# A change to a kernel

A Trainium2 kernel in Tile. Each change is traced through the code before it is run; then its result is given, and at the end why.

## The inputs

From the reference program:

~~~python
D_MODEL = 1024
BATCH = 1
SEQ = 256
DEPTH = 1
DEC_BATCH = 1
DEC_SEQ = 1024
PAST_LEN = 128
MLA_HEADS = 16
QK_NOPE = 64
QK_ROPE = 32
V_DIM = 64
Q_LORA = 384
KV_LORA = 256
ROPE_THETA = 10000.0
DIL_CONFIGS = ((128, 1), (512, 4), (2048, 16))
DIL_HEADS_PER_GROUP = 4
DIL_HEADS = DIL_HEADS_PER_GROUP * len(DIL_CONFIGS)
DIL_HEAD_DIM = 64
D_FF = 2816
CONV_WIDTH = 3
Q_BLOCK = 128
EPS = 1e-6
IN_SPLITS = (Q_LORA, KV_LORA, QK_ROPE, 3 * DIL_HEADS * DIL_HEAD_DIM, D_MODEL, D_MODEL)
IN_COLS = Q_LORA + KV_LORA + QK_ROPE + 3 * DIL_HEADS * DIL_HEAD_DIM + 2 * D_MODEL
kernel_name = 'hybrid_mla_dilated_convffn_adaln_encoder'
_drawn_inputs = setup_inputs
def setup_inputs(seed: int = 0) -> dict:
    key = jax.random.key(seed)
    ks = jax.random.split(key, 24)
    f32 = jnp.float32
    def nrm(k, shape, fan_in):
        return jax.random.normal(k, shape, f32) * (fan_in ** -0.5)
    def gain(k, shape):
        return 1.0 + 0.05 * jax.random.normal(k, shape, f32)
    L = DEPTH
    return {
        'x_prompt': jax.random.normal(ks[0], (BATCH, SEQ, D_MODEL), f32),
        'x_sample': jax.random.normal(ks[1], (DEC_BATCH, DEC_SEQ, D_MODEL), f32),
        'c_prompt': jax.random.normal(ks[2], (BATCH, D_MODEL), f32),
        'c_sample': jax.random.normal(ks[3], (DEC_BATCH, D_MODEL), f32),
        'ada_w': nrm(ks[4], (L, D_MODEL, 6 * D_MODEL), D_MODEL),
        'ada_b': 0.02 * jax.random.normal(ks[5], (L, 6 * D_MODEL), f32),
        'norm1_g': gain(ks[6], (L, D_MODEL)),
        'w_in': nrm(ks[7], (L, D_MODEL, IN_COLS), D_MODEL),
        'q_norm_g': gain(ks[8], (L, Q_LORA)),
        'kv_norm_g': gain(ks[9], (L, KV_LORA)),
        'w_uq': nrm(ks[10], (L, Q_LORA, MLA_HEADS * (QK_NOPE + QK_ROPE)), Q_LORA),
        'w_ukv': nrm(ks[11], (L, KV_LORA, MLA_HEADS * (QK_NOPE + V_DIM)), KV_LORA),
        'p_a': nrm(ks[12], (L, MLA_HEADS * V_DIM, D_MODEL), MLA_HEADS * V_DIM),
        'p_b': nrm(ks[13], (L, DIL_HEADS_PER_GROUP * DIL_HEAD_DIM, D_MODEL), DIL_HEADS_PER_GROUP * DIL_HEAD_DIM),
        'w_out': nrm(ks[14], (L, D_MODEL, D_MODEL), D_MODEL),
        'norm2_g': gain(ks[15], (L, D_MODEL)),
        'w_up': nrm(ks[16], (L, D_MODEL, 2 * D_FF), D_MODEL),
        'conv_w': nrm(ks[17], (L, CONV_WIDTH, D_FF), CONV_WIDTH),
        'conv_b': 0.02 * jax.random.normal(ks[18], (L, D_FF), f32),
        'w_down': nrm(ks[19], (L, D_FF, D_MODEL), D_FF),
        'normf_g': gain(ks[20], (D_MODEL,)),
    }
def setup_inputs(seed=0):
    import zlib
    import numpy as np
    out = dict(_drawn_inputs(seed))
    spreads = {}
    factors = {'norm1_g': 2.966, 'q_norm_g': 8.0, 'kv_norm_g': 6.303, 'conv_b': 6.439, 'norm2_g': 3.683}
    for name, (base, spread) in spreads.items():
        noise = np.random.default_rng([zlib.crc32(name.encode()), seed]).standard_normal(out[name].shape)
        drawn = base * np.exp(spread * noise) if base else spread * noise
        out[name] = __import__('jax').numpy.asarray(drawn.astype(out[name].dtype))
    for name, factor in factors.items():
        out[name] = (out[name] * factor).astype(out[name].dtype)
    return out
~~~

## The kernel

This version passes the check below. Parts that the changes do not touch are left out, as marked.

~~~python
from contextlib import ExitStack
import concourse.bass as bass
import concourse.tile as tile
from concourse import mybir
from concourse.masks import make_identity
from concourse._compat import with_exitstack
F32 = mybir.dt.float32
F32R = mybir.dt.float32r
AF = mybir.ActivationFunctionType
ALU = mybir.AluOpType
AX = mybir.AxisListType
PSUM = bass.MemoryType.PSUM
P = 128
D = 1024
KD = D // P
SS = 1024
SP = 256
T = SS + SP
NT = T // P
NS = SS // P
CH = ((0, 512), (512, 512), (1024, 256))
REQ = (0, 0, 1)
EPS = 1e-6
QLR, KVL = 384, 256
NH = 16
DFF = 2816
NF = DFF // P
OFF_KV = QLR
OFF_KR = QLR + KVL
OFF_D = OFF_KR + 32
OFF_GA = OFF_D + 2304
OFF_GB = OFF_GA + D
STEP_S = (1, 4, 8)
STEP_P = (1, 2, 2)
MSCALE = 96 ** -0.5
# ... lines 36 to 45 left out
):
# ... lines 47 to 49 left out
    def mk(pool, shape, dt=F32, tag=None, bufs=None):
        count[0] += 1
        kw = {}
        if bufs is not None:
            kw["bufs"] = bufs
        return pool.tile(shape, dt, name=f"{tag or 't'}_{count[0]}", tag=tag or f"u{count[0]}", **kw)
    def open_pool(name, side=None, space=None):
        kw = dict(space=space) if space is not None else dict(side=side)
        cm = tc.tile_pool(name=name, bufs=1, reuse_waits="tile", **kw)
        return cm, cm.__enter__()
    def close_pool(cm):
        cm[0].__exit__(None, None, None)
    def f32(ap):
        return ap.bitcast(F32)
    def dve_tt(out, a, b, op):
        nc.vector.tensor_tensor(out=out, in0=a, in1=b, op=op)
    def pool_tt(out, a, b, op):
        nc.gpsimd.tensor_tensor(out=out, in0=a, in1=b, op=op)
    def sub_dve(out, a, h):
        dve_tt(out, a, f32(h), ALU.subtract)
    def sub_pool(out, a, h):
        pool_tt(out, a, f32(h), ALU.subtract)
    def mm3(ps, wh, wl, xh, xl):
        n = len(wh)
        for k in range(n):
            nc.tensor.matmul(ps, lhsT=wh[k], rhs=xh[k], start=(k == 0), stop=False)
            nc.tensor.matmul(ps, lhsT=wh[k], rhs=xl[k], start=False, stop=False)
        for k in range(n):
            nc.tensor.matmul(ps, lhsT=wl[k], rhs=xh[k], start=False, stop=(k == n - 1))
    const = ctx.enter_context(tc.tile_pool(name="const", bufs=1, side="left"))
    dram = ctx.enter_context(tc.tile_pool(name="dram", bufs=1, space=bass.MemoryType.DRAM))
# ... lines 81 to 90 left out
    gt_d = dram.tile([2, KD, 2, P], F32, name="gt_d")
    ga_d = dram.tile([KD, P, T], F32, name="ga_d")
    mb_d = dram.tile([KD, P, T], F32, name="mb_d")
    st_d = dram.tile([2, 3, 2, 2, T], F32, name="st_d")
    wt_d = dram.tile([2, 3, 2, T], F32, name="wt_d")
    kr_d = dram.tile([2, 33, T], F32R, name="kr_d")
    v_d = dram.tile([KD, P, NT, 2, 2, 64], F32R, name="v_d")
    m_d = dram.tile([NH, T], F32R, name="m_d")
    qr_d = dram.tile([2, 4 * P, T], F32R, name="qr_d")
    oa_d = dram.tile([KD, P, T], F32, name="oa_d")
    z_d = dram.tile([KD, 2, T], F32, name="z_d")
    rz_d = dram.tile([KD, 2, T], F32, name="rz_d")
    x2_d = dram.tile([NT, P, D], F32, name="x2_d")
    def x_rows(i):
        return xs[i * P:(i + 1) * P, :] if i < NS else xp[(i - NS) * P:(i - NS + 1) * P, :]
    def newton(y, v, t, tt, ts):
        tt(t, y, y, ALU.mult)
        tt(t, t, v, ALU.mult)
        ts(out=t, in0=t, scalar1=-0.5, scalar2=1.5, op0=ALU.mult, op1=ALU.add)
        tt(y, y, t, ALU.mult)
    def rstd_small(pool, ssq, n, scale, tag):
        v = mk(pool, [P, n], tag=tag + "v", bufs=2)
        s = mk(pool, [P, n], tag=tag + "s", bufs=2)
        y = mk(pool, [P, n], tag=tag + "y", bufs=2)
        nc.vector.tensor_scalar(out=v, in0=ssq, scalar1=scale, scalar2=EPS, op0=ALU.mult, op1=ALU.add)
        nc.scalar.activation(out=s, in_=v, func=AF.Sqrt)
        nc.vector.reciprocal(out=y, in_=s)
        newton(y, v, s, dve_tt, nc.vector.tensor_scalar)
        return y
    def ada_chunk(c, load, bank, tile_):
        ps = [bank() for _ in range(2)]
# ... lines 122 to 137 left out
    def gain_cols(dst, s_, v0, half):
        hs = slice(4 * half, 4 * half + 4)
        for r in range(2):
            nc.vector.scalar_tensor_tensor(out=dst[:, hs, r], in0=modT[:, KD * s_ + 4 * half:KD * s_ + 4 * half + 4, r], scalar=1.0,
                                           in1=vecT[:, v0 + 4 * half:v0 + 4 * half + 4], op0=ALU.add, op1=ALU.mult)
    def gate_rows(w, s_, bank, tile_):
        ps = bank()
        nc.tensor.transpose(ps[0:2 * KD, 0:P], modT[:, KD * s_:KD * s_ + KD, :].rearrange("p k r -> p (k r)"), ident)
        t = tile_()
        nc.vector.tensor_copy(t[0:2 * KD, 0:P], ps[0:2 * KD, 0:P])
        nc.sync.dma_start(out=gt_d[w].rearrange("k r p -> (k r) p"), in_=t[0:2 * KD, 0:P])
    def modulate(tpool, ps, n, scale, shift, dst_h, dst_l, tag="modt", bufs=3):
        t = mk(tpool, [P, 512], tag=tag, bufs=bufs)
        nc.scalar.activation(out=t[:, 0:n], in_=ps, func=AF.Identity, scale=scale, bias=shift)
        nc.vector.tensor_copy(dst_h, t[:, 0:n])
        sub_pool(dst_l, t[:, 0:n], dst_h)
    def load_w(pool, src, m, kn, bufs, tag="w"):
        kt = src.shape[0] // P
        wh, wl = [], []
        for k0 in range(0, kt, kn):
            n = min(kn, kt - k0)
            raw = mk(pool, [P, kn, m], tag=tag + "r", bufs=bufs[0])
            nc.sync.dma_start(out=raw[:, 0:n, :], in_=src[k0 * P:(k0 + n) * P, :].rearrange("(k p) m -> p k m", p=P))
            h = mk(pool, [P, kn, m], F32R, tag=tag + "h", bufs=bufs[1])
            lo = mk(pool, [P, kn, m], F32R, tag=tag + "l", bufs=bufs[2])
            nc.scalar.copy(out=h[:, 0:n, :], in_=raw[:, 0:n, :])
            sub_pool(lo[:, 0:n, :], raw[:, 0:n, :], h[:, 0:n, :])
            wh += [h[:, k, :] for k in range(n)]
            wl += [lo[:, k, :] for k in range(n)]
        return wh, wl
# ... lines 168 to 171 left out
    def bankA():
        return mk(psA[1], [P, 512], tag="tr", bufs=8)
# ... lines 174 to 195 left out
        c0, n = CH[c]
# ... lines 197 to 217 left out
    for c, (c0, n) in enumerate(CH):
# ... lines 219 to 235 left out
    WB = (2, 4, 4)
# ... lines 237 to 239 left out
    def rtile(dt=F32):
        return mk(cpl, [P, T], dt, tag="R", bufs=11)
    def stile():
        return mk(cpl, [P, 512], tag="sm", bufs=6)
    def pp():
        return mk(psC[1], [P, 512], tag="pp", bufs=2)
    def cls(ap, g, i):
        if i < NS:
            v, st, base = ap[:, 0:SS], STEP_S[g], i * P
        else:
            v, st, base = ap[:, SS:T], STEP_P[g], (i - NS) * P
        if st == 1:
            return v[:, base:base + P]
        v = v.rearrange("p (i r) -> p r i", r=st)
        r, o = divmod(base, v.shape[2])
        return v[:, r, o:o + P]
    def by_class(ap, g, c):
        c0, n = CH[c]
        st = STEP_S[g] if c < 2 else STEP_P[g]
        if st == 1:
            return ap[:, c0:c0 + n]
        if c < 2:
            return ap[:, 0:SS].rearrange("p (r i) -> p i r", r=st)[:, c0 // st:(c0 + n) // st, :]
        return ap[:, SS:T].rearrange("p (r i) -> p i r", r=st)
    def natural(ap, g, c):
        st = STEP_S[g] if c < 2 else STEP_P[g]
        return ap if st == 1 else ap.rearrange("p (i r) -> p i r", r=st)
    V0 = [(0, 64)] + [(64 + P * j, P) for j in range(7)] + [(960, 64), (1024, P), (1152, P)]
    vts = []
    for g in range(3):
        col = OFF_D + 1536 + 256 * g
        wh, wl = [], []
# ... lines 272 to 333 left out
    for _ in project(0, 0, qk[0, 0]):
        pass
    for pair in range(2):
        nts = []
        for g in range(3):
# ... lines 339 to 357 left out
            for i in range(NT):
# ... lines 359 to 399 left out
                for bi, (b, off, m) in enumerate(blocks):
                    for h in range(2):
                        hs = slice(64 * h, 64 * h + 64)
                        vc = P * pair + 64 * h
                        nc.tensor.matmul(oo[h][hs, :], lhsT=vg[b][0:m, vc:vc + 64],
                                         rhs=pt[0:m, 256 * bi + P * h:256 * bi + P * h + P],
                                         start=(bi == 0), stop=(bi == len(blocks) - 1), tile_position=(0, 64 * h))
                for h in range(2):
                    hs = slice(64 * h, 64 * h + 64)
                    if h:
                        nc.vector.tensor_copy(cls(nt, g, i)[hs, :], oo[h][hs, :])
                    else:
                        nc.scalar.copy(out=cls(nt, g, i)[hs, :], in_=oo[h][hs, :])
                next(side, None)
            nts.append(nt)
            ps = pp()
            nc.tensor.transpose(ps[0:40, 0:P], stat, ident)
# ... lines 417 to 419 left out
        RW = 36
# ... lines 421 to 423 left out
        for g in range(3):
            st, sp_ = STEP_S[g], STEP_P[g]
            for s, full in ((0, mx), (1, zs)):
                ld = stile()[0:RW, 0:P] if g else full[:, 0, :]
                for h in range(2):
                    src = st_d[pair, g, s, h]
                    for d0, nb, lo_, hi, r_ in ((NS * h, NS, 0, SS, st), (32 + 2 * h, 2, SS, T, sp_)):
                        if r_ == 1:
                            nc.sync.dma_start(out=ld[d0:d0 + nb, :], in_=src[lo_:hi].rearrange("(b n) -> b n", n=P))
# ... lines 433 to 435 left out
                if g:
                    for rows_, r_ in ((slice(0, 2 * NS), st), (slice(32, RW), sp_)):
                        nc.vector.tensor_copy(full[rows_, g].rearrange("b (i r) -> b i r", r=r_),
                                              ld[rows_].rearrange("b (r i) -> b i r", r=r_))
# ... lines 440 to 445 left out
        dve_tt(zs, mx, zs, ALU.mult)
        dve_tt(lo, zs[:, 0], zs[:, 1], ALU.add)
        dve_tt(lo, lo, zs[:, 2], ALU.add)
        nc.vector.reciprocal(out=lo, in_=lo)
        for g in range(3):
            dve_tt(mx[:, g], mx[:, g], lo, ALU.mult)
            for h in range(2):
                nc.sync.dma_start(out=wt_d[pair, g, h, 0:SS].rearrange("(b n) -> b n", n=P), in_=mx[NS * h:NS * h + NS, g])
                nc.sync.dma_start(out=wt_d[pair, g, h, SS:T].rearrange("(b n) -> b n", n=P), in_=mx[32 + 2 * h:34 + 2 * h, g])
        oh, ol = rtile(F32R), rtile(F32R)
        for c, (c0, n) in enumerate(CH):
            cs_ = slice(c0, c0 + n)
            for g in range(3):
                wb = stile()
                for h in range(2):
                    nc.sync.dma_start(out=wb[64 * h:64 * h + 64, 0:n], in_=wt_d[pair, g, h, cs_].partition_broadcast(64))
                pool_tt(nts[g][:, cs_], nts[g][:, cs_], wb[:, 0:n], ALU.mult)
            dve_tt(nts[0][:, cs_], nts[0][:, cs_], nts[1][:, cs_], ALU.add)
            dve_tt(nts[0][:, cs_], nts[0][:, cs_], nts[2][:, cs_], ALU.add)
            nc.scalar.copy(out=oh[:, cs_], in_=nts[0][:, cs_])
            sub_dve(ol[:, cs_], nts[0][:, cs_], oh[:, cs_])
        obH.append(oh)
        obL.append(ol)
    if "ob" in dbg:
        for p_ in range(2):
            nc.sync.dma_start(out=dbg["ob"][p_], in_=f32(obH[p_]))
            nc.sync.dma_start(out=dbg["ob"][2 + p_], in_=f32(obL[p_]))
    def gate(col, finish):
        wh, wl = load_w(wpl, w_in[:, col:col + P], P, 4, WB)
        for c, (c0, n) in enumerate(CH):
            ps = pp()
            mm3(ps[:, 0:n], wh, wl, [t[:, c0:c0 + n] for t in hH], [t[:, c0:c0 + n] for t in hL])
            s = stile()
            nc.scalar.activation(out=s[:, 0:n], in_=ps[:, 0:n], func=AF.Sigmoid)
            finish(c, c0, n, s)
    def spare():
        return mk(psC[1], [P, 512], tag="PT", bufs=2)
    for m in range(KD):
        def put(c, c0, n, s, m=m):
            nc.sync.dma_start(out=ga_d[m, :, c0:c0 + n], in_=s[:, 0:n])
# ... lines 486 to 491 left out
    for m in range(KD):
        bh, bl = load_w(wpl, p_b[:, P * m:P * m + P], P, 4, WB)
        def fin(c, c0, n, s, m=m, bh=bh, bl=bl):
            ps = spare()
            mm3(ps[:, 0:n], bh, bl, [t[:, c0:c0 + n] for t in obH], [t[:, c0:c0 + n] for t in obL])
            dve_tt(s[:, 0:n], ps[:, 0:n], s[:, 0:n], ALU.mult)
            nc.sync.dma_start(out=mb_d[m, :, c0:c0 + n], in_=s[:, 0:n])
        gate(OFF_GB + P * m, fin)
    close_pool(psC)
    close_pool(ccm)
    if "ga" in dbg:
        nc.sync.dma_start(out=dbg["ga"], in_=ga_d)
        nc.sync.dma_start(out=dbg["mb"], in_=mb_d)
    if stop == "C":
        close_pool(wcm)
        close_pool(hcm)
        return
    lcm = open_pool("lat", "right")
    cqH = [mk(lcm[1], [P, T], F32R) for _ in range(3)]
    cqL = [mk(lcm[1], [P, T], F32R) for _ in range(3)]
    ckH = [mk(lcm[1], [P, T], F32R) for _ in range(2)]
    ckL = [mk(lcm[1], [P, T], F32R) for _ in range(2)]
    bcm = open_pool("b", "right")
    bpl = bcm[1]
    psB = open_pool("psB", space=PSUM)
    def bt_():
        return mk(bpl, [P, 512], tag="sm", bufs=8)
    def pb():
        return mk(psB[1], [P, 512], tag="pb", bufs=4)
    def latent(col, kn, width, v0, dh, dl):
        sums = [None] * 3
        raws = [mk(bpl, [P, T], tag="raw", bufs=3) for _ in range(kn)]
        for j in range(kn):
            wh, wl = load_w(wpl, w_in[:, col + P * j:col + P * j + P], P, 4, WB)
            for c, (c0, n) in enumerate(CH):
                ps = pb()
                mm3(ps[:, 0:n], wh, wl, [t[:, c0:c0 + n] for t in hH], [t[:, c0:c0 + n] for t in hL])
                nc.vector.tensor_copy(raws[j][:, c0:c0 + n], ps[:, 0:n])
                if j == 0:
                    sums[c] = mk(bpl, [P, n], tag=f"sum{c}", bufs=1)
                    nc.scalar.activation(out=sums[c], in_=ps[:, 0:n], func=AF.Square)
                else:
                    q = bt_()
                    nc.scalar.activation(out=q[:, 0:n], in_=ps[:, 0:n], func=AF.Square)
                    pool_tt(sums[c], sums[c], q[:, 0:n], ALU.add)
        ps = pb()
        for i in range(NT):
# ... lines 539 to 541 left out
        for c, (c0, n) in enumerate(CH):
            rep = pb()
            for o in range(n // P):
                dg = mk(bpl, [P, P], tag="dg", bufs=4)
                nc.vector.tensor_scalar(out=dg, in0=ident, scalar1=y[:, 4 * c + o:4 * c + o + 1], scalar2=None, op0=ALU.mult)
                nc.tensor.matmul(rep[:, P * o:P * o + P], lhsT=ones, rhs=dg, start=True, stop=True)
            for j in range(kn):
                t = bt_()
                nc.vector.scalar_tensor_tensor(out=t[:, 0:n], in0=raws[j][:, c0:c0 + n], scalar=vecT[:, v0 + j:v0 + j + 1],
# ... lines 551 to 553 left out
    SWAP = [(i + 16) % 32 for i in range(32)]
    def rope(ps, rows_, c, put, co, si, sw, h, lo):
        c0, n = CH[c]
        nc.sync.dma_start(out=co[0:rows_, 0:n], in_=rope_cos[0:rows_, c0:c0 + n])
        nc.sync.dma_start(out=si[0:rows_, 0:n], in_=rope_sin[0:rows_, c0:c0 + n])
        r = slice(0, rows_)
        nc.vector.stream_shuffle(sw[r, 0:n], ps[r, 0:n], SWAP)
        dve_tt(co[r, 0:n], ps[r, 0:n], co[r, 0:n], ALU.mult)
        pool_tt(si[r, 0:n], sw[r, 0:n], si[r, 0:n], ALU.mult)
        dve_tt(co[r, 0:n], co[r, 0:n], si[r, 0:n], ALU.add)
        nc.scalar.copy(out=h[r, 0:n], in_=co[r, 0:n])
        (sub_pool if c == 1 else sub_dve)(lo[r, 0:n], co[r, 0:n], h[r, 0:n])
        put(h, lo)
    one = bt_()
    nc.vector.memset(one[0:10, 0:P], 1.0)
    nc.sync.dma_start(out=f32(kr_d)[0, 32].rearrange("(a b) -> a b", b=P), in_=one[0:10, 0:P])
    latent(OFF_KV, 2, KVL, V_KN, ckH, ckL)
    wh, wl = load_w(bpl, w_in[:, OFF_KR:OFF_KR + 32], 32, 8, (1, 1, 1), tag="wk")
    for c, (c0, n) in enumerate(CH):
        ps = pb()
        mm3(ps[0:32, 0:n], wh, wl, [t[:, c0:c0 + n] for t in hH], [t[:, c0:c0 + n] for t in hL])
        def put(h, lo, c0=c0, n=n):
            nc.sync.dma_start(out=f32(kr_d)[0, 0:32, c0:c0 + n], in_=f32(h)[0:32, 0:n])
            nc.sync.dma_start(out=f32(kr_d)[1, 0:32, c0:c0 + n], in_=f32(lo)[0:32, 0:n])
        rope(ps, 32, c, put, bt_(), bt_(), bt_(), *[mk(bpl, [P, 512], F32R, tag=t, bufs=2) for t in ("rh", "rl")])
    latent(0, 3, QLR, V_QN, cqH, cqL)
    close_pool(hcm)
    close_pool(psB)
    close_pool(bcm)
    mcm = open_pool("m", "left")
    mpl = mcm[1]
    psM = open_pool("psM", space=PSUM)
    okeep = {}
    def mi():
        return mk(psM[1], [P, 512], tag="mi", bufs=2)
    def ms(dt=F32, tag="ms", bufs=2):
        return mk(mpl, [P, 512], dt, tag=tag, bufs=bufs)
    qts = {}
    kts = {}
    vts = {}
    accs = {}
    def value_load(p_):
        vts[p_] = mk(mpl, [P, NT, 2, 2, 64], F32R, tag="V", bufs=2)
        nc.sync.dma_start(out=f32(vts[p_]), in_=f32(v_d)[p_])
    def project_pair(p_, what):
        src, xh, xl, dst, bufs = (w_uq, cqH, cqL, qts, 4) if what == "q" else (w_ukv, ckH, ckL, kts, 3)
        wh, wl = load_w(wpl, src[:, P * p_:P * p_ + P], P, 3, WB)
        ts_ = [[mk(mpl, [P, T], F32R, tag=what + s, bufs=bufs) for s in "HL"] for _ in range(2)]
        for c0, n in CH:
            ps = mi()
            mm3(ps[:, 0:n], wh, wl, [t[:, c0:c0 + n] for t in xh], [t[:, c0:c0 + n] for t in xl])
            nc.scalar.copy(out=ts_[0][0][:, c0:c0 + n], in_=ps[:, 0:n])
            sub_dve(ts_[0][1][:, c0:c0 + n], ps[:, 0:n], ts_[0][0][:, c0:c0 + n])
            yield
        for s in range(2):
            nc.sync.dma_start(out=f32(ts_[1][s])[0:64, :], in_=f32(ts_[0][s])[64:128, :])
        for hh in range(2):
            h = 2 * p_ + hh
            for s in range(2):
                if what == "q":
                    nc.sync.dma_start(out=f32(ts_[hh][s])[64:96, :], in_=f32(qr_d)[s, 32 * h:32 * h + 32, :])
                else:
                    e = 33 - s
                    nc.sync.dma_start(out=f32(ts_[hh][s])[64:64 + e, :], in_=f32(kr_d)[s, 0:e])
            dst[h] = ts_[hh]
    def row_max(h):
        qh, ql = qts[h]
        kh = kts[h][0]
        m2 = mk(mpl, [P, NS, 2], tag="m2", bufs=2)
        nm = mk(mpl, [P, NT], tag="nm", bufs=2)
        for i in range(NT):
            a = qh[0:96, P * i:P * i + P]
            if i < NS:
                for c in range(2):
                    ps = mi()
                    nc.tensor.matmul(ps, lhsT=a, rhs=kh[0:96, 512 * c:512 * c + 512], start=True, stop=True)
                    nc.vector.reduce_max(out=m2[:, i, c:c + 1], in_=ps, axis=AX.X)
                    yield
            else:
                ps = mi()
                nc.tensor.matmul(ps[:, 0:256], lhsT=a, rhs=kh[0:96, SS:T], start=True, stop=True)
                nc.vector.reduce_max(out=nm[:, i:i + 1], in_=ps[:, 0:256], axis=AX.X)
        yield
        dve_tt(nm[:, 0:NS], m2[:, :, 0], m2[:, :, 1], ALU.max)
        ps = mi()
        nc.tensor.transpose(ps[0:NT, 0:P], nm, ident)
        mr = mk(mpl, [NT, P], F32R, tag="mr", bufs=2)
        nc.scalar.activation(out=mr, in_=ps[0:NT, 0:P], func=AF.Copy, scale=-1.0)
        nc.sync.dma_start(out=f32(m_d)[h].rearrange("(i q) -> i q", q=P), in_=f32(mr))
        nc.sync.dma_start(out=f32(ql)[96:97, :], in_=f32(m_d)[h:h + 1, :])
        yield
    def soft(ps):
        p_, ph, pl = ms(tag="p", bufs=3), ms(F32R, "ph", 3), ms(F32R, "pl", 3)
        nc.scalar.activation(out=p_, in_=ps, func=AF.Exp, scale=MSCALE)
        nc.scalar.activation(out=ph, in_=ps, func=AF.Exp, scale=MSCALE)
        sub_dve(pl, p_, ph)
        return p_, ph, pl
    def finish_o(o, h, c0, n):
        hh = h % 2
        hs = slice(64 * hh, 64 * hh + 64)
        keep = h // 2 == KD - 1
        t = (okeep["o"][:, c0:c0 + n] if keep else ms()[:, 0:n])[hs]
        nc.scalar.copy(out=t, in_=o[0:64, 0:n])
        dve_tt(t, o[64:128, 0:n], t, ALU.add)
        if not keep:
            nc.sync.dma_start(out=oa_d[h // 2, hs, c0:c0 + n], in_=t)
    def row_sums(p2):
        for c0, n in CH:
            zb = mi()
            for g in range(2):
                nc.tensor.matmul(zb[32 * g:32 * g + 32, 0:n], lhsT=ones[:, 0:32], rhs=accs[2 * p2 + g][:, c0:c0 + n],
                                 start=True, stop=True, tile_position=(0, 32 * g))
            zr = ms()
            nc.scalar.copy(out=zr[0:64, 0:n], in_=zb[0:64, 0:n])
            for g in range(2):
                nc.sync.dma_start(out=z_d[p2, g:g + 1, c0:c0 + n], in_=zr[32 * g:32 * g + 1, 0:n])
            yield
        zc = mk(mpl, [P, 20], tag="zc", bufs=2)
        nc.sync.dma_start(out=zc, in_=z_d[p2].rearrange("g (a b) -> (g a) b", b=20))
        nc.vector.reciprocal(out=zc, in_=zc)
        nc.sync.dma_start(out=rz_d[p2].rearrange("g (a b) -> (g a) b", b=20), in_=zc)
    def attend(h, side, slots):
        qh, ql = qts[h]
        kh, kl = kts[h]
        v = vts[h // 2]
        hh = h % 2
        acc = accs[h] = mk(mpl, [P, T], tag="acc", bufs=3)
        o = [mk(psM[1], [P, 512], tag="O", bufs=2) for _ in range(2)]
        done = [0.0, 0]
        def fill():
            done[0] += slots / 15.0
            while done[1] < done[0]:
                done[1] += 1
                next(side, None)
        def scores(kt, ps, c0, n):
            ks = slice(P * kt, P * kt + P)
            cs_ = slice(c0, c0 + n)
            nc.tensor.matmul(ps, lhsT=kh[0:96, ks], rhs=qh[0:96, cs_], start=True, stop=False)
            nc.tensor.matmul(ps, lhsT=kl[0:96, ks], rhs=qh[0:96, cs_], start=False, stop=False)
            nc.tensor.matmul(ps, lhsT=kh[0:97, ks], rhs=ql[0:97, cs_], start=False, stop=True)
        def values(kt, pair_):
            for c in range(2):
                _, ph, pl = pair_[c]
                w = v[:, kt, hh].rearrange("p s d -> p (s d)")
                nc.tensor.matmul(o[c], lhsT=w, rhs=ph, start=(kt == 0), stop=False)
                nc.tensor.matmul(o[c], lhsT=w, rhs=pl, start=False, stop=(kt == NS - 1))
        pend = None
        for kt in range(NS):
            got = []
            for c in range(2):
                ps = mk(psM[1], [P, 512], tag="S", bufs=4)
                scores(kt, ps, 512 * c, 512)
                e = soft(ps)
                a = acc[:, 512 * c:512 * c + 512]
                if kt == 0:
                    nc.gpsimd.tensor_scalar(out=a, in0=e[0], scalar1=1.0, scalar2=1.0, op0=ALU.mult, op1=ALU.mult)
                else:
                    pool_tt(a, a, e[0], ALU.add)
                got.append(e)
                fill()
            if pend is not None:
                values(kt - 1, pend)
            pend = got
        ps = mk(psM[1], [P, 512], tag="S", bufs=4)
        for j in range(2):
            scores(NS + j, ps[:, 256 * j:256 * j + 256], SS, 256)
        e = soft(ps)
        pool_tt(acc[:, SS:T], e[0][:, 0:256], e[0][:, 256:512], ALU.add)
        values(NS - 1, pend)
        for c in range(2):
            finish_o(o[c], h, 512 * c, 512)
        op = mk(psM[1], [P, 512], tag="O", bufs=2)
        for j in range(2):
            for q in range(2):
                nc.tensor.matmul(op[:, 0:256], lhsT=v[:, NS + j, hh].rearrange("p s d -> p (s d)"),
                                 rhs=e[1 + q][:, 256 * j:256 * j + 256], start=(j == 0 and q == 0), stop=(j == 1 and q == 1))
        finish_o(op, h, SS, 256)
        for _ in side:
            pass
    def chain(*gens):
        for g_ in gens:
            yield from g_
    def pb():
        return mk(psM[1], [P, 512], tag="S", bufs=4)
    def values_out(q):
        wh, wl = load_w(wpl, w_ukv[:, 1024 + 256 * q:1280 + 256 * q], 256, 2, WB)
        for i in range(NT):
            t = slice(P * i, P * i + P)
            ps = pb()
            mm3(ps[:, 0:256], [a[:, t] for a in ckH], [a[:, t] for a in ckL], wh, wl)
            s = ps[:, 0:256].rearrange("p (r h d) -> p r h d", r=2, h=2)
            vt = ms(F32R, "ph" if i % 2 else "pl", 3).rearrange("p (r h s d) -> p r h s d", r=2, h=2, s=2)
            nc.scalar.copy(out=vt[:, :, :, 0, :], in_=s)
            dve_tt(vt[:, :, :, 1, :], s, f32(vt[:, :, :, 0, :]), ALU.subtract)
            nc.sync.dma_start(out=f32(v_d)[2 * q:2 * q + 2, :, i].rearrange("r p h s d -> p r (h s d)"),
                              in_=f32(vt).rearrange("p r h s d -> p r (h s d)"))
    def rope_q(j):
        wh, wl = load_w(wpl, w_uq[:, 1024 + P * j:1024 + P * j + P], P, 3, WB)
        for c, (c0, n) in enumerate(CH):
            ps = pb()
            mm3(ps[:, 0:n], wh, wl, [t[:, c0:c0 + n] for t in cqH], [t[:, c0:c0 + n] for t in cqL])
            def put(h, lo):
                for s, t in enumerate((h, lo)):
                    nc.sync.dma_start(out=f32(qr_d)[s, P * j:P * j + P, c0:c0 + n], in_=f32(t)[:, 0:n])
            rope(ps, P, c, put, ms(tag="p", bufs=3), mk(mpl, [P, T], tag="acc", bufs=3), ms(), ms(F32R, "ph", 3), ms(F32R, "pl", 3))
    def run(gen):
        for _ in gen:
            pass
    values_out(0)
    run(project_pair(0, "k"))
    rope_q(0)
    values_out(1)
    run(project_pair(0, "q"))
    rope_q(1)
    run(row_max(0))
    values_out(2)
    rope_q(2)
    values_out(3)
    rope_q(3)
    value_load(0)
    def prep(k, c, pool, stage, dst):
        c0, n = CH[c]
        cs_ = slice(c0, c0 + n)
        h, lo = dst(), dst()
        oaH[c][k], oaL[c][k] = h, lo
        if k == KD - 1:
            t = okeep["o"][:, cs_]
            if c == 0:
                dve_tt(t, t, okeep["z"][:, cs_], ALU.mult)
        else:
            t, rz = [mk(pool, [P, 512], tag=stage, bufs=4)[:, 0:n] for _ in range(2)]
            nc.sync.dma_start(out=t, in_=oa_d[k, :, cs_])
            for g in range(2):
                nc.sync.dma_start(out=rz[64 * g:64 * g + 64, :], in_=rz_d[k, g, cs_].partition_broadcast(64))
            dve_tt(t, t, rz, ALU.mult)
        nc.scalar.copy(out=h, in_=t)
        (sub_dve if k == KD - 1 else sub_pool)(lo, t, h)
    def x0():
        return mk(opl, [P, 512], F32R, tag="x0", bufs=2 * KD)
    def prep_some(ks):
        for k in ks:
            prep(k, 0, opl, "or", x0)
            yield
    pa_w = {}
    def pa_load(m):
        pa_w[m] = load_w(wpl, p_a[:, P * m:P * m + P], P, 4, WB)
    def pa_some(ms_):
        for m in ms_:
            pa_load(m)
            yield
    if "cqH" in dbg:
        for j in range(3):
            nc.sync.dma_start(out=dbg["cqH"][j], in_=f32(cqH[j]))
        for j in range(2):
            nc.sync.dma_start(out=dbg["ckH"][j], in_=f32(ckH[j]))
        nc.sync.dma_start(out=dbg["kr"], in_=f32(kr_d)[:, 0:32])
        nc.sync.dma_start(out=dbg["qr"], in_=f32(qr_d))
        nc.sync.dma_start(out=dbg["gt"], in_=gt_d)
        nc.sync.dma_start(out=dbg["mod"][0], in_=modT[:, 24:32, :])
        nc.sync.dma_start(out=dbg["mod"][1], in_=g2)
    if stop == "B":
        close_pool(psM)
        close_pool(mcm)
        close_pool(lcm)
        close_pool(wcm)
        return
    oaH, oaL = [[None] * KD for _ in CH], [[None] * KD for _ in CH]
    for h in range(NH):
        p2 = h // 2
        gens, slots = [], 0
        if h % 2 == 0:
            if p2 + 1 < KD:
                value_load(p2 + 1)
            gens.append(row_max(h + 1))
            slots += 18
            if p2:
                gens.append(row_sums(p2 - 1))
                slots += 3
            if p2 + 1 < KD:
                gens.append(project_pair(p2 + 1, "q"))
                slots += 3
        elif p2 + 1 < KD:
            gens.append(project_pair(p2 + 1, "k"))
            gens.append(row_max(h + 1))
            slots += 21
        if h == NH - 2:
            close_pool(lcm)
            ocm = open_pool("oa", "right")
            opl = ocm[1]
            okeep["o"] = mk(opl, [P, T], tag="o7", bufs=1)
            gens.append(prep_some(range(KD - 2)))
            slots += KD - 2
        if h == NH - 1:
            gens += [pa_some((0,)), prep_some((KD - 2,)), pa_some((1,))]
            slots += 3
        attend(h, chain(*gens), slots)
    okeep["z"] = mk(mpl, [P, T], tag="acc", bufs=3)
    for c0, n in CH:
        zb = mk(psM[1], [P, 512], tag="S", bufs=4)
        for g in range(2):
            nc.tensor.matmul(zb[64 * g:64 * g + 64, 0:n], lhsT=ones[:, 0:64], rhs=accs[NH - 2 + g][:, c0:c0 + n],
                             start=True, stop=True, tile_position=(0, 64 * g))
        nc.vector.reciprocal(out=okeep["z"][:, c0:c0 + n], in_=zb[:, 0:n])
        if c0 == 0:
            prep(KD - 1, 0, opl, "or", x0)
        else:
            o7 = okeep["o"][:, c0:c0 + n]
            dve_tt(o7, o7, okeep["z"][:, c0:c0 + n], ALU.mult)
    close_pool(psM)
    close_pool(mcm)
    if "oa" in dbg:
        nc.sync.dma_start(out=dbg["oa"], in_=oa_d)
        nc.sync.dma_start(out=dbg["rz"], in_=rz_d)
    if stop == "M":
        close_pool(ocm)
        close_pool(wcm)
        return
    ucm = open_pool("mh", "left")
    upl = ucm[1]
    def chunk_set(c):
        return [mk(upl, [P, CH[c][1]], F32R, tag=f"R{c}", bufs=2 * KD) for _ in range(KD)]
    ecm = open_pool("e", "right")
    epl = ecm[1]
    psE = open_pool("psE", space=PSUM)
    def mm3_part(ps, w, x, ks, first, last):
        (wh, wl), (xh, xl) = w, x
        for k in ks:
            nc.tensor.matmul(ps, lhsT=wh[k], rhs=xh[k], start=first and k == ks[0], stop=False)
            nc.tensor.matmul(ps, lhsT=wh[k], rhs=xl[k], start=False, stop=False)
        for k in ks:
            nc.tensor.matmul(ps, lhsT=wl[k], rhs=xh[k], start=False, stop=last and k == ks[-1])
    mgH, mgL = [chunk_set(c) for c in range(3)], [chunk_set(c) for c in range(3)]
    def merge(ms_, c):
        c0, n = CH[c]
        cs_ = slice(c0, c0 + n)
        pss = [mk(psE[1], [P, 512], tag="pe", bufs=8)[:, 0:n] for _ in ms_]
        x = (oaH[c], oaL[c])
        if len(ms_) > 1:
            for m, ps in zip(ms_, pss):
                mm3_part(ps, pa_w[m], x, range(KD - 1), True, False)
            for m, ps in zip(ms_, pss):
                mm3_part(ps, pa_w[m], x, range(KD - 1, KD), False, True)
        else:
            mm3_part(pss[0], pa_w[ms_[0]], x, range(KD), True, True)
        for m, ps in zip(ms_, pss):
# ... lines 899 to 901 left out
            dve_tt(ga, ps, ga, ALU.mult)
            pool_tt(ga, ga, mb, ALU.add)
            nc.scalar.copy(out=mgH[c][m], in_=ga)
            sub_dve(mgL[c][m], ga, mgH[c][m])
    merge((0, 1), 0)
    for m in range(2, KD):
        pa_load(m)
        merge((m,), 0)
        for c in (1, 2):
            ks = (m - 2, m + 4) if m < 4 else (m - 2,)
            for k in ks:
                prep(k, c, opl, "or", lambda: mk(epl, [P, CH[c][1]], F32R))
    for m in range(KD):
        pa_load(m)
        for c in (1, 2):
            merge((m,), c)
    close_pool(psE)
    close_pool(ecm)
    fcm = open_pool("f", "right")
    fpl = fcm[1]
    psF = open_pool("psF", space=PSUM)
    wo = []
    for hf in range(2):
        fs = slice(512 * hf, 512 * hf + 512)
        hi, lo = [], []
        for k in range(KD):
# ... lines 928 to 931 left out
            (sub_pool if k % 2 else sub_dve)(l_, raw, h_)
            hi.append(h_)
            lo.append(l_)
        wo.append((hi, lo))
    h2H, h2L = [], []
    gts = {}
    def out_half(c, i, hf, x2):
        c0, n = CH[c]
        t0 = c0 + P * i
        tsl = slice(P * i, P * i + P)
        fs = slice(512 * hf, 512 * hf + 512)
        x = mk(opl, [P, 512], tag="or", bufs=4)
        nc.sync.dma_start(out=x, in_=x_rows(t0 // P)[:, fs])
        ps = mk(psF[1], [P, 512], tag="o", bufs=4)
        mm3(ps, [a[:, tsl] for a in mgH[c]], [a[:, tsl] for a in mgL[c]], *wo[hf])
        dve_tt(x2[:, fs], ps, gts[REQ[c]][:, fs], ALU.mult)
        pool_tt(x2[:, fs], x2[:, fs], x, ALU.add)
    def out_norm(c, i, x2):
        nc.sync.dma_start(out=x2_d[CH[c][0] // P + i], in_=x2)
        ssq = mk(fpl, [P, 1], tag="ssq", bufs=4)
        junk = mk(fpl, [P, D], tag="junk", bufs=1)
        nc.scalar.activation(out=junk, in_=x2, func=AF.Square, accum_out=ssq)
        y = rstd_small(fpl, ssq, 1, 1.0 / D, "rf")
        nc.scalar.activation(out=x2, in_=x2, func=AF.Copy, scale=y)
    def second(c, x2s):
        c0, n = CH[c]
        r = REQ[c]
        h2H.append(chunk_set(c))
        h2L.append(chunk_set(c))
        for k in range(KD):
            ps = mk(psF[1], [P, 512], tag="tr", bufs=4)
            for i in range(n // P):
                nc.tensor.transpose(ps[:, i * P:(i + 1) * P], x2s[i][:, k * P:(k + 1) * P], ident)
            modulate(opl, ps[:, 0:n], n, g2[:, k, r:r + 1], modT[:, 3 * KD + k, r:r + 1], h2H[c][k], h2L[c][k], "or", 4)
            yield
    def x2_tile():
        return mk(fpl, [P, D], tag="x2", bufs=5)
    side = iter(())
    for c, (c0, n) in enumerate(CH):
        nt = n // P
        if c != 1:
            gt1 = mk(opl, [P, T], tag="o7", bufs=1)[:, 0:D]
            nc.sync.dma_start(out=gt1.rearrange("p (k n) -> p k n", k=KD), in_=gt_d[0, :, REQ[c], :].partition_broadcast(P))
            gts[REQ[c]] = gt1
# ... lines 976 to 983 left out
        else:
            for i in range(nt):
                x2s.append(x2_tile())
                for hf in range(2):
                    out_half(c, i, hf, x2s[i])
                    if i == 0 and hf == 0:
                        for _ in side:
                            pass
                out_norm(c, i, x2s[i])
        side = second(c, x2s)
    for _ in side:
        pass
    close_pool(psF)
    close_pool(fcm)
    close_pool(ocm)
    close_pool(wcm)
    if "x2" in dbg:
        nc.sync.dma_start(out=dbg["x2"], in_=x2_d)
# ... lines 1002 to 1005 left out
    if stop == "F":
        close_pool(ucm)
        return
    gcm = open_pool("g", "right")
    gpl = gcm[1]
    psG = open_pool("psG", space=PSUM)
    acc = [mk(gpl, [P, D]) for _ in range(NT)]
    gt2 = [mk(gpl, [P, D]) for _ in range(2)]
    for r in range(2):
        nc.sync.dma_start(out=gt2[r].rearrange("p (k n) -> p k n", k=KD), in_=gt_d[1, :, r, :].partition_broadcast(P))
    def premix(i):
        x2 = mk(gpl, [P, D], tag="dr", bufs=2)
        nc.sync.dma_start(out=x2, in_=x2_d[i])
        pool_tt(acc[i], acc[i], gt2[0 if i < NS else 1], ALU.mult)
        dve_tt(acc[i], acc[i], x2, ALU.add)
    def final_norm(tiles, ssq):
        y = rstd_small(gpl, ssq, len(tiles), 1.0 / D, "rg")
        for j, (i, o) in enumerate(tiles):
            nc.scalar.activation(out=o, in_=o, func=AF.Copy, scale=y[:, j:j + 1])
            nc.sync.dma_start(out=out_s[i * P:(i + 1) * P, :] if i < NS else out_p[(i - NS) * P:(i - NS + 1) * P, :], in_=o)
    NCH = NF // 2
    for ch in range(NCH):
        acts, downs = [], []
        for f in (2 * ch, 2 * ch + 1):
            u = mk(psG[1], [P, 1536], tag="u", bufs=1)
            g_ = mk(psG[1], [P, 1536], tag="gv", bufs=1)
            for dst, col in ((u, P * f), (g_, DFF + P * f)):
                wh, wl = load_w(gpl, w_up[:, col:col + P], P, 4, (2, 4, 5))
                for c, (c0, n) in enumerate(CH):
                    mm3(dst[:, c0:c0 + n], wh, wl, h2H[c], h2L[c])
# ... lines 1036 to 1093 left out
_NAMES = ["x_sample", "x_prompt", "c_sample", "c_prompt", "ada_w", "ada_b", "norm1_g", "w_in", "q_norm_g", "kv_norm_g",
          "w_uq", "w_ukv", "p_a", "p_b", "w_out", "norm2_g", "w_up", "conv_w", "conv_b", "w_down", "normf_g"]
_OUTS = [("out_0_dram", (SP, D)), ("out_1_dram", (SS, D))]
def _constants():
# ... lines 1098 to 1102 left out
    cos = np.tile(np.concatenate([cos, cos]), (4, 1)).astype(f)
    sin = np.tile(np.concatenate([-sin, sin]), (4, 1)).astype(f)
    slopes = f(2.0) ** (f(-8.0) * np.arange(1, 13, dtype=f) / f(12))
    p = np.arange(P)[:, None]
    def table(dist, ok, g, dil):
        s = slopes[4 * g:4 * g + 4, None, None]
        return np.where(ok[None], f(8) * (-s * (dist[None] * dil).astype(f)), f(-1e30)).astype(f)
# ... lines 1110 to 1137 left out
def kernel(**inputs):
# ... lines 1139 to 1145 left out
    args = [nc.dram_tensor(k, a.shape, _mybir.dt.from_np(a.dtype), kind="ExternalInput").ap() for k, a in arrays.items()]
    for name, shape in _OUTS:
        args.append(nc.dram_tensor(name, shape, _mybir.dt.from_np(_np.dtype("float32")), kind="ExternalOutput").ap())
# ... lines 1149 to 1151 left out
    got = r.results[0]
    return got["out_0_dram"].reshape(1, SP, D), got["out_1_dram"].reshape(1, SS, D)
~~~

## The check

Each version is built for the chip and then run in the instruction-level simulator with its race detector on. The run must end, and the outputs must be finite and agree with the reference within bounds. A version can fail by a data race, a semaphore race, a deadlock, NaN or inf, wrong values, a read of memory that it has not written, or a refusal by the build. The simulator fills memory that was never written with NaN and refuses most reads of bytes that still belong to an earlier tile. Tile gives a tile its slot at its first write; tiles of one tag take their slots in the order in which the code first writes them, while other ready work may be reordered; a deadlock over slots is found when the kernel is built.

## Change 1, to the kernel above

~~~diff
--- before.py
+++ after.py
@@ -584,6 +584,7 @@
     mpl = mcm[1]
     psM = open_pool("psM", space=PSUM)
     okeep = {}
+    LEAD = 3500
     def mi():
         return mk(psM[1], [P, 512], tag="mi", bufs=2)
     def ms(dt=F32, tag="ms", bufs=2):
@@ -601,10 +602,16 @@
         ts_ = [[mk(mpl, [P, T], F32R, tag=what + s, bufs=bufs) for s in "HL"] for _ in range(2)]
         for c0, n in CH:
             ps = mi()
-            mm3(ps[:, 0:n], wh, wl, [t[:, c0:c0 + n] for t in xh], [t[:, c0:c0 + n] for t in xl])
+            kn = len(xh)
+            for k in range(kn):
+                for w, x in ((wh, xh), (wh, xl), (wl, xh)):
+                    nc.tensor.matmul(ps[:, 0:n], lhsT=w[k], rhs=x[k][:, c0:c0 + n], start=(k == 0 and w is wh and x is xh),
+                                     stop=(k == kn - 1 and w is wl))
+                if k < kn - 1:
+                    yield 3 * n
             nc.scalar.copy(out=ts_[0][0][:, c0:c0 + n], in_=ps[:, 0:n])
             sub_dve(ts_[0][1][:, c0:c0 + n], ps[:, 0:n], ts_[0][0][:, c0:c0 + n])
-            yield
+            yield 3 * n
         for s in range(2):
             nc.sync.dma_start(out=f32(ts_[1][s])[0:64, :], in_=f32(ts_[0][s])[64:128, :])
         for hh in range(2):
@@ -628,12 +635,12 @@
                     ps = mi()
                     nc.tensor.matmul(ps, lhsT=a, rhs=kh[0:96, 512 * c:512 * c + 512], start=True, stop=True)
                     nc.vector.reduce_max(out=m2[:, i, c:c + 1], in_=ps, axis=AX.X)
-                    yield
+                    yield 512
             else:
                 ps = mi()
                 nc.tensor.matmul(ps[:, 0:256], lhsT=a, rhs=kh[0:96, SS:T], start=True, stop=True)
                 nc.vector.reduce_max(out=nm[:, i:i + 1], in_=ps[:, 0:256], axis=AX.X)
-        yield
+                yield 256
         dve_tt(nm[:, 0:NS], m2[:, :, 0], m2[:, :, 1], ALU.max)
         ps = mi()
         nc.tensor.transpose(ps[0:NT, 0:P], nm, ident)
@@ -641,7 +648,8 @@
         nc.scalar.activation(out=mr, in_=ps[0:NT, 0:P], func=AF.Copy, scale=-1.0)
         nc.sync.dma_start(out=f32(m_d)[h].rearrange("(i q) -> i q", q=P), in_=f32(mr))
         nc.sync.dma_start(out=f32(ql)[96:97, :], in_=f32(m_d)[h:h + 1, :])
-        yield
+        ready.add(h)
+        yield 0
     def soft(ps):
         p_, ph, pl = ms(tag="p", bufs=3), ms(F32R, "ph", 3), ms(F32R, "pl", 3)
         nc.scalar.activation(out=p_, in_=ps, func=AF.Exp, scale=MSCALE)
@@ -667,69 +675,65 @@
             nc.scalar.copy(out=zr[0:64, 0:n], in_=zb[0:64, 0:n])
             for g in range(2):
                 nc.sync.dma_start(out=z_d[p2, g:g + 1, c0:c0 + n], in_=zr[32 * g:32 * g + 1, 0:n])
-            yield
+            yield 4 * n
         zc = mk(mpl, [P, 20], tag="zc", bufs=2)
         nc.sync.dma_start(out=zc, in_=z_d[p2].rearrange("g (a b) -> (g a) b", b=20))
         nc.vector.reciprocal(out=zc, in_=zc)
         nc.sync.dma_start(out=rz_d[p2].rearrange("g (a b) -> (g a) b", b=20), in_=zc)
-    def attend(h, side, slots):
-        qh, ql = qts[h]
-        kh, kl = kts[h]
-        v = vts[h // 2]
-        hh = h % 2
-        acc = accs[h] = mk(mpl, [P, T], tag="acc", bufs=3)
-        o = [mk(psM[1], [P, 512], tag="O", bufs=2) for _ in range(2)]
-        done = [0.0, 0]
-        def fill():
-            done[0] += slots / 15.0
-            while done[1] < done[0]:
-                done[1] += 1
-                next(side, None)
-        def scores(kt, ps, c0, n):
+    class Head:
+        def __init__(self, h):
+            self.h, self.hh = h, h % 2
+            self.q, self.k, self.v = qts[h], kts[h], vts[h // 2]
+            self.acc = accs[h] = mk(mpl, [P, T], tag="acc", bufs=3)
+            self.o = None
+        def scores(self, ps, kt, c0, n):
+            (qh, ql), (kh, kl) = self.q, self.k
             ks = slice(P * kt, P * kt + P)
             cs_ = slice(c0, c0 + n)
             nc.tensor.matmul(ps, lhsT=kh[0:96, ks], rhs=qh[0:96, cs_], start=True, stop=False)
             nc.tensor.matmul(ps, lhsT=kl[0:96, ks], rhs=qh[0:96, cs_], start=False, stop=False)
             nc.tensor.matmul(ps, lhsT=kh[0:97, ks], rhs=ql[0:97, cs_], start=False, stop=True)
-        def values(kt, pair_):
-            for c in range(2):
-                _, ph, pl = pair_[c]
-                w = v[:, kt, hh].rearrange("p s d -> p (s d)")
-                nc.tensor.matmul(o[c], lhsT=w, rhs=ph, start=(kt == 0), stop=False)
-                nc.tensor.matmul(o[c], lhsT=w, rhs=pl, start=False, stop=(kt == NS - 1))
-        pend = None
-        for kt in range(NS):
+        def w(self, kt):
+            return self.v[:, kt, self.hh].rearrange("p s d -> p (s d)")
+        def step(self, kt, fill):
             got = []
+            if kt == NS:
+                ps = mk(psM[1], [P, 512], tag="S", bufs=4)
+                for j in range(2):
+                    self.scores(ps[:, 256 * j:256 * j + 256], NS + j, SS, 256)
+                e = soft(ps)
+                pool_tt(self.acc[:, SS:T], e[0][:, 0:256], e[0][:, 256:512], ALU.add)
+                fill()
+                return [e]
             for c in range(2):
                 ps = mk(psM[1], [P, 512], tag="S", bufs=4)
-                scores(kt, ps, 512 * c, 512)
+                self.scores(ps, kt, 512 * c, 512)
                 e = soft(ps)
-                a = acc[:, 512 * c:512 * c + 512]
+                a = self.acc[:, 512 * c:512 * c + 512]
                 if kt == 0:
                     nc.gpsimd.tensor_scalar(out=a, in0=e[0], scalar1=1.0, scalar2=1.0, op0=ALU.mult, op1=ALU.mult)
                 else:
                     pool_tt(a, a, e[0], ALU.add)
                 got.append(e)
                 fill()
-            if pend is not None:
-                values(kt - 1, pend)
-            pend = got
-        ps = mk(psM[1], [P, 512], tag="S", bufs=4)
-        for j in range(2):
-            scores(NS + j, ps[:, 256 * j:256 * j + 256], SS, 256)
-        e = soft(ps)
-        pool_tt(acc[:, SS:T], e[0][:, 0:256], e[0][:, 256:512], ALU.add)
-        values(NS - 1, pend)
-        for c in range(2):
-            finish_o(o[c], h, 512 * c, 512)
-        op = mk(psM[1], [P, 512], tag="O", bufs=2)
-        for j in range(2):
-            for q in range(2):
-                nc.tensor.matmul(op[:, 0:256], lhsT=v[:, NS + j, hh].rearrange("p s d -> p (s d)"),
-                                 rhs=e[1 + q][:, 256 * j:256 * j + 256], start=(j == 0 and q == 0), stop=(j == 1 and q == 1))
-        finish_o(op, h, SS, 256)
-        for _ in side:
-            pass
+            return got
+        def values(self, kt, es):
+            if kt == NS:
+                op = mk(psM[1], [P, 512], tag="O", bufs=2)
+                for j in range(2):
+                    for q in range(2):
+                        nc.tensor.matmul(op[:, 0:256], lhsT=self.w(NS + j), rhs=es[0][1 + q][:, 256 * j:256 * j + 256],
+                                         start=(j == 0 and q == 0), stop=(j == 1 and q == 1))
+                finish_o(op, self.h, SS, 256)
+                return
+            if kt == 0:
+                self.o = [mk(psM[1], [P, 512], tag="O", bufs=2) for _ in range(2)]
+            for c in range(2):
+                nc.tensor.matmul(self.o[c], lhsT=self.w(kt), rhs=es[c][1], start=(kt == 0), stop=False)
+                nc.tensor.matmul(self.o[c], lhsT=self.w(kt), rhs=es[c][2], start=False, stop=(kt == NS - 1))
+                if kt == NS - 1:
+                    finish_o(self.o[c], self.h, 512 * c, 512)
+    ready = set()
     def chain(*gens):
         for g_ in gens:
             yield from g_
@@ -793,14 +797,14 @@
     def prep_some(ks):
         for k in ks:
             prep(k, 0, opl, "or", x0)
-            yield
+            yield 1000
     pa_w = {}
     def pa_load(m):
         pa_w[m] = load_w(wpl, p_a[:, P * m:P * m + P], P, 4, WB)
     def pa_some(ms_):
         for m in ms_:
             pa_load(m)
-            yield
+            yield 1000
     if "cqH" in dbg:
         for j in range(3):
             nc.sync.dma_start(out=dbg["cqH"][j], in_=f32(cqH[j]))
@@ -818,35 +822,56 @@
         close_pool(wcm)
         return
     oaH, oaL = [[None] * KD for _ in CH], [[None] * KD for _ in CH]
+    def tail_pools():
+        nonlocal opl, ocm
+        close_pool(lcm)
+        ocm = open_pool("oa", "right")
+        opl = ocm[1]
+        okeep["o"] = mk(opl, [P, T], tag="o7", bufs=1)
+        yield 0
+    ocm = opl = None
+    def stream():
+        for p_ in range(KD):
+            yield from row_max(2 * p_ + 1)
+            if p_:
+                assert 2 * p_ in accs
+                yield from row_sums(p_ - 1)
+            else:
+                yield 4 * T
+            if p_ + 1 < KD:
+                yield from project_pair(p_ + 1, "q")
+                yield from project_pair(p_ + 1, "k")
+                yield from row_max(2 * p_ + 2)
+            else:
+                yield from tail_pools()
+                yield from prep_some(range(KD - 2))
+                yield from pa_some((0,))
+                yield from prep_some((KD - 2,))
+                yield from pa_some((1,))
+    per = (34 * 256 * 2 + 4 * T + 15 * T) / 34
+    todo = stream()
+    state = [LEAD, 0.0]
+    def fill():
+        state[0] += per
+        while state[1] < state[0]:
+            c = next(todo, None)
+            if c is None:
+                return
+            state[1] += c
+    pend = None
     for h in range(NH):
-        p2 = h // 2
-        gens, slots = [], 0
-        if h % 2 == 0:
-            if p2 + 1 < KD:
-                value_load(p2 + 1)
-            gens.append(row_max(h + 1))
-            slots += 18
-            if p2:
-                gens.append(row_sums(p2 - 1))
-                slots += 3
-            if p2 + 1 < KD:
-                gens.append(project_pair(p2 + 1, "q"))
-                slots += 3
-        elif p2 + 1 < KD:
-            gens.append(project_pair(p2 + 1, "k"))
-            gens.append(row_max(h + 1))
-            slots += 21
-        if h == NH - 2:
-            close_pool(lcm)
-            ocm = open_pool("oa", "right")
-            opl = ocm[1]
-            okeep["o"] = mk(opl, [P, T], tag="o7", bufs=1)
-            gens.append(prep_some(range(KD - 2)))
-            slots += KD - 2
-        if h == NH - 1:
-            gens += [pa_some((0,)), prep_some((KD - 2,)), pa_some((1,))]
-            slots += 3
-        attend(h, chain(*gens), slots)
+        while h not in ready:
+            state[1] += next(todo)
+        if h % 2 == 0 and h // 2 + 1 < KD:
+            value_load(h // 2 + 1)
+        hd = Head(h)
+        for kt in range(NS + 1):
+            es = hd.step(kt, fill)
+            if pend is not None:
+                pend[0].values(pend[1], pend[2])
+            pend = (hd, kt, es)
+    pend[0].values(pend[1], pend[2])
+    run(todo)
     okeep["z"] = mk(mpl, [P, T], tag="acc", bufs=3)
     for c0, n in CH:
         zb = mk(psM[1], [P, 512], tag="S", bufs=4)
~~~

### Trace

1. Hunks in order.
 - `LEAD = 3500`: a Python number.
 - `project_pair`: `mm3` inlined with a new product order, yields in mid-accumulation while an `mi` bank is held, and yields carry costs.
 - `row_max`: cost yields, one per prompt tile too, and `ready.add(h)`.
 - `row_sums`: cost `4 * n`.
 - `attend` becomes class `Head`: `step` writes tags S, p, ph, pl and `acc`. `values` writes tag O, reads V, and calls `finish_o`.
 - `prep_some`, `pa_some`: cost 1000.
 - Driver: `tail_pools`, one `stream()` over all pairs, budgeted `fill()`, and `pend` carried across heads. `value_load` stays in the head loop.

2. Inlined product. For kn=3 (q) the order per k is wh·xh, wh·xl, wl·xh. `start` holds only at k=0 with `w is wh and x is xh`; the second triple has `x is xl`, so start is False. `stop` holds at k=2 with wl. The k side has `w_ukv` with 256 rows, so kn=2 and `len(wh)` is 2. One start clears the bits of its own bank, and the rest accumulate. Between yields other matmuls go to S and O tiles, which are other banks. The stream is sequential, so no second `mi` tile is first written in between. Banks: mi 2 + O 2 + S 4 = 8. Only rounding order changes.

3. Cost totals. `row_max`: 16·512 + 2·256 = 8704. `row_sums`: 4·1280 = 5120. q: 9·1280 = 11520. k: 6·1280 = 7680. One pair costs 17408 + 5120 + 19200 = 41728. `per` = 41728/34 = 1227.3, and a head fills 8·2 + 1 = 17 times, so a pair's budget is 41728 as well. The pair-0 branch `yield 4 * T` keeps the total. Relative to pair p, the budget is 3500 at the start of head 2p and 24364 at the start of head 2p+1.

4. Can `assert 2 * p_ in accs` fire? It runs when the stream goes past 8704 relative. Before `Head(2p)` the budget is at most 3500, and the overshoot there is below 512. The stream passes 8704 at the fifth fill of head 2p (3500 + 6136 = 9636), at kt=2, when `accs[2p]` exists. The assert holds for every p from 1 to 7.

5. Is each head's row max issued before its scores? Row max 2p+1 ends at 8704, before 24364. Row max 2p+2 ends at 41728, and head 2p+2 starts at 45228. Head 0 is added by `run(row_max(0))`, and `ready = set()` is executed before that call. `while h not in ready` therefore never has to turn. Each `row_max` evaluates `qts[h]` and `kts[h]` on its first `next`, after `dst[h]` is set by the preceding projections.

6. Tag acc, 3 slots. Head 2p+1 takes the slot of head 2p-2, whose last reader is `row_sums(p-1)`. That runs from 8704 to 13824, fills 5 to 9 of head 2p, before head 2p+1 writes. It reads `accs[2p-1]`, including `[:, SS:T]`, written in step NS of a head already issued. Head 2p takes the slot of 2p-3, read by `row_sums(p-2)` earlier. At the end, `okeep["z"]` takes head 13's slot, whose reader is `row_sums(6)`. The three slots are enough.

7. Tags qH/qL (4) and kH/kL (3). The q projection p+1 writes from after 13824, during head 2p. It reuses heads 2p-2 and 2p-1, whose scores are all issued. The k projection starts at 25344, reached on fill 1 of head 2p+1 (budget 25591). Tile 2p+2 takes the slot of 2p-1, and tile 2p+3 that of 2p. Head 2p's nine steps are over by then, and pended `values` read neither q nor k. No k writer has to wait for a reader issued later.

8. Tag V, 2 slots. `value_load(p+1)` is issued before head 2p's step 0, yet head 2p-1's `values(NS)` still reads `vts[p-1]` through `self.v` and comes after step 0. Does the load overwrite it, or form a cycle? The release of a tile depends on all its accessors, the later one included, so the DMA waits for those matmuls. They need `es` of step NS (issued earlier), and an O slot freed by `finish_o(o[0])` (issued earlier). That `finish_o` needs an `ms` tile whose oa_d store is also issued before the load. Nothing in step 0 or `values(NS)` reads `vts[p+1]`; its first reader is head 2p+2. The wait runs one way.

9. Tags p/ph/pl, 3 slots. In the steady state `pend` holds two and the step writes two, so the c=1 exp waits on `values(kt-1)`, which is issued after it. The old loop had that same order of writer and later reader, and those matmuls depend only on work issued earlier. New seam: let E be the tile of step NS. Step 0's two tiles take slots freed by `values(NS-1)` for c=0 and c=1, issued before. Step 1's first tile takes E's, read by `values(NS)`, issued before step 1. Step 1's second waits on `values(0)` for c=0. That needs an O tile.

10. Tag O, 2 slots, in order: o0, o1, op, then o0', o1' of the next head. op takes o0's slot and o0' takes o1's, both freed by `finish_o` calls inside `values(NS-1)`. o1' takes op's, freed by `finish_o(op)` issued before step 1. Each wait of step 1 points to work issued earlier or to `values(0)`, whose own needs are earlier. `finish_o` inside the c loop reads `o[c]` only after its stop matmul.

11. Tag ms, 2 slots. `finish_o` and `row_sums` tiles are freed by their own DMAs to oa_d and z_d. In the sync queue these wait on ACT and DVE work issued before them; none waits on a future head.

12. Tail. For p=7, `tail_pools` runs when the budget passes 13824: fill 9 of head 14 gives 14545, at kt=4. The first use of `okeep["o"]` is head 14's `values(7)`, issued in the kt=8 iteration. The last readers of lat, `project_pair(7, "k")`, are in pair 6. `opl` and `ocm` are bound in the enclosing function by `ocm = opl = None`, so `nonlocal` is legal and `x0` sees the new pool. `prep(6)` is issued after 13824 + 7000 = 20824, late in head 14. Head 13's last oa_d store is issued after head 14's step 0, and rz_d[6] in fill 9. Both writers precede the reads.

13. Tags in the tail. Tag x0 has 14 tiles from prep 0..6 and 2 from prep 7, and bufs is 16. `pa_load(0)` and `pa_load(1)` hold 2 tiles each of the 4 `wh`, and no other `load_w` comes until the merge has read them. Their earlier issue meets no competitor.

14. End of loop. The final `pend[0].values` issues head 15's prompt values, then `run(todo)` drains. `accs[14]` and `accs[15]` are complete before the last sums, and `okeep["o"]` is complete before `prep(7, 0)`. No new operand reaches PSUM from Pool.

15. Weighing. No step left a fault. The riskiest new access is the V load issued before head 2p-1's last read. It is closed by the release that counts every accessor and by the last reader's needs all lying earlier. The next risk is the assert, closed by 3500 being less than 8704. The forecast is a pass.

Verdict before the run: it passes the check (chance of passing: 88 in 100).

### Result

The version passed the check.

## Why change 1 passed

A near version read memory that it had not written, or went out of bounds:

~~~text
RuntimeError: Attempt to read data for sbuf tensor acc_2810_12345 (id: 1718) accessed memory that's potentially conflicting with
  - acc_2483_11248 (line 55, id: 1510)
~~~

From that version to this one:

~~~diff
--- before.py
+++ after.py
@@ -835,5 +835,8 @@
             yield from row_max(2 * p_ + 1)
             if p_:
+                assert 2 * p_ in accs
                 yield from row_sums(p_ - 1)
+            else:
+                yield 4 * T
             if p_ + 1 < KD:
                 yield from project_pair(p_ + 1, "q")
@@ -846,5 +849,5 @@
                 yield from prep_some((KD - 2,))
                 yield from pa_some((1,))
-    per = (36 * 256 * 2 + 4 * T + 15 * T) / 34
+    per = (34 * 256 * 2 + 4 * T + 15 * T) / 34
     todo = stream()
     state = [LEAD, 0.0]
~~~

The easiest break is `row_sums` being issued before `Head.step` has written the accumulator it reads. In this version `yield 4 * T` makes every pair before the last cost 41728, and `per` gives 34 · 1227.3 = 41728. The lead at the start of head 2p therefore stays 3500, under the 8704 of `row_max`. `row_sums(p_ - 1)` starts at the fifth fill of head 2p, after head 2p-1 has written `self.acc[:, SS:T]`.

The near version lacked that yield, so pair 0 cost 36608, while `36 * 256 * 2` raised the budget to 42752 a pair. By recount the lead becomes 9644 at head 2 and grows by 1024 a pair. At head 12 it would be 14764. The last chunk of `row_sums(5)`, due at 12800, then falls on fill 16 of head 11 (13507), before step `NS` writes `[:, SS:T]`. Those bytes still belong to the older `acc` tile, as the message says of two `acc` tiles. The head is likely; the message gives no head number.

The deciding rule comes from the code and the check: a read issued before its writer gets no dependency on it. The assert only guards this order; the two cost lines keep it.

On a chip. No chip run of this version is shown, and a pass in the simulator leaves that open.

The trace in hindsight. The forecast was right. Step 6 decided it, with the lead from steps 3 and 4: `row_sums` reads `[:, SS:T]` "written in step NS of a head already issued". Recounted: 24364, 9636, 14545 and 25591 hold, and the fourth fill stands at 8409, still under 8704. Step 4 treated the assert as a risk of firing and did not say that a growing lead would make `row_sums` read an unfinished accumulator; step 6 covers the read. The pass settles, for the simulator, the doubts about V, O and the p/ph/pl slots across heads. No step rested on left-out lines.

To carry over. When side work is paced by a cost budget, add up the stream's cost and the budget for each period, the first included. A lead that grows can issue a reader before the tile's last writer.
